# A change to a kernel

A Trainium2 kernel in Tile. Each change is traced through the code before it is run; then its result is given, and at the end why.

## The inputs

From the reference program:

~~~python
D_MODEL = 1024
BATCH = 1
SEQ = 256
DEPTH = 2
CHUNK = 64
Q_BLOCK = 128
MLA_HEADS = 8
MLA_NOPE = 64
MLA_ROPE = 32
MLA_V = 64
Q_LORA = 384
KV_LORA = 256
ROPE_THETA = 10000.0
SB_HEADS = 8
SB_DIM = 64
C_HEADS = 16
C_DIM = 64
LEFT_CHUNKS = 8
BAND = (LEFT_CHUNKS + 1) * CHUNK
REL_CLIP = 256
D_FF = -(-8 * D_MODEL // (3 * 256)) * 256
EVEN_IN = Q_LORA + KV_LORA + MLA_ROPE + 3 * SB_HEADS * SB_DIM
MIX_EVEN = MLA_HEADS * MLA_V + SB_HEADS * SB_DIM
MIX_ODD = C_HEADS * C_DIM
N_EVEN = (DEPTH + 1) // 2
N_ODD = DEPTH // 2
RMS_EPS = 1e-6
DEPTH_2 = 1
N_META = 16
D_CONV = D_MODEL
CONV_WIDTH = 31
N_HEADS = 8
HEAD_DIM = 128
N_KV_HEADS = 2
N_IDX_HEADS = 8
IDX_DIM = 64
TOPK_MAX = 256
D_FF_2 = 2816
FFN_CONV_WIDTH = 3
EPS = 1e-6
META_BONUS = 1e30
COLS = (
    2 * D_CONV,
    N_HEADS * HEAD_DIM,
    N_KV_HEADS * HEAD_DIM,
    N_KV_HEADS * HEAD_DIM,
    N_IDX_HEADS * IDX_DIM,
    IDX_DIM,
    N_IDX_HEADS,
    2 * D_MODEL,
)
D_IN_PROJ = sum(COLS)
def setup_inputs(seed=0):
    out = dict(first_inputs(seed))
    for name, value in second_inputs(seed + 1).items():
        if name != "x":
            out[name + "_2"] = value
    return out
def setup_inputs(seed=0):
    import zlib
    import numpy as np
    out = dict(_drawn_inputs(seed))
    spreads = {}
    factors = {'ev_g_cq': 5.797,
     'ev_g_ckv': 4.306,
     'od_rel_bias': 9.857,
     'conv_ln_g_2': 2.795,
     'conv_ln_b_2': 8.0,
     'conv_dw_b_2': 8.0,
     'ffn_dw_b_2': 8.0}
    for name, (base, spread) in spreads.items():
        noise = np.random.default_rng([zlib.crc32(name.encode()), seed]).standard_normal(out[name].shape)
        drawn = base * np.exp(spread * noise) if base else spread * noise
        out[name] = __import__('jax').numpy.asarray(drawn.astype(out[name].dtype))
    for name, factor in factors.items():
        out[name] = (out[name] * factor).astype(out[name].dtype)
    return out
~~~

## The kernel

This version passes the check below. Parts that the changes do not touch are left out, as marked.

~~~python
import math
from contextlib import ExitStack
import numpy as np
import concourse.bass as bass
import concourse.tile as tile
from concourse import mybir
from concourse._compat import with_exitstack
import concourse._compat as _compat
def _warn_once_fixed(msg, *args, **kwargs):
    kwargs.pop("level", None)
_compat.warn_once_per_call_stack = _warn_once_fixed
_compat.log.warn_once_per_call_stack = _warn_once_fixed
try:
    import concourse.bass as _b
    _b.log.warn_once_per_call_stack = _warn_once_fixed
except Exception:
    pass
F32 = mybir.dt.float32
F32R = mybir.dt.float32r
AF = mybir.ActivationFunctionType
OP = mybir.AluOpType
AX = mybir.AxisListType
PSUM = bass.MemoryType.PSUM
D = 1024
KT = 8
S = 256
NM = 16
T2 = S + NM
TQ = S + 2
Q0 = NM - 2
EPS = 1e-6
BIG = 1e30
DFF = 2816
CW = 31
CW_PAD = 32
TOPK = (S + NM) // 4
GATES = (3, 1)
WO = 4
def _cols(a, n):
    return np.arange(a, a + n)
def chunk_specs():
    specs = []
    def add(name, blocks):
        specs.append((name, blocks))
    def mt(name, w, l, cols, nk=8):
        add(name, [(w, l, k, cols) for k in range(nk)])
    def wide(name, w, l, cols, kts):
        add(name, [(w, l, k, cols) for k in kts])
# ... lines 49 to 74 left out
    def conv_tile(name):
        mt(name, "w_in_2", 0, _cols(1024 * (name[1] == "g") + 128 * int(name[2]), 128))
    def ffn(l):
        for g in range(12):
            if g < 11:
                for n in ("gate", "up"):
                    for m in (2 * g, 2 * g + 1):
                        mt(f"{n}{l}_{m}", "w_" + n, l, _cols(128 * m, 128))
            if g:
                for k in (2 * g - 2, 2 * g - 1):
                    wide(f"down{l}_{k}", "w_down", l, _cols(0, 1024), [k])
            if l == 1 and 11 - len(PRE) <= g < 11:
                conv_tile(PRE[g - 11 + len(PRE)])
# ... lines 88 to 111 left out
    def gate():
        m, i = gt.pop(0)
        mt(f"gt2{m}{i}", "w_in_2", 0, _cols(o_g + 1024 * m + 128 * i, 128))
    for i in range(2):
        mt(f"q2{i}", "w_in_2", 0, _cols(o_q + 128 * i, 128))
    for _ in range(GATES[0]):
# ... lines 118 to 122 left out
    for _ in range(GATES[1]):
        gate()
    def out_tiles(n, w, i0, i1):
        for i in range(i0, i1):
            mt(f"{n}{i}", w, 0, _cols(128 * i, 128))
# ... lines 128 to 142 left out
VECS = [
# ... lines 144 to 158 left out
NVEC = _o
NGAIN = 45
_CONST = {}
def _const_layout():
    o, split = 0, []
    for part in ((("ident", 128), ("e0", 2)),
                 (("tri", 128), ("dup32", 128), ("sbm", 384), ("mla", 384), ("qtab0", 256), ("qtab1", 256),
                  ("krtab", 256)),
                 (("perm128", 128), ("perm64", 128), ("dup64", 128), ("cos128", T2), ("sin128", T2),
                  ("cos64", T2), ("sin64", T2), ("kitab", T2), ("cm0", 256), ("cm1", 256), ("ext", 32), ("sel", 32))):
        split.append(o)
        for name, n in part:
            _CONST[name] = (o, n)
            o += n
    return o, split
NCONST, CSPLIT = _const_layout()
def const_array():
    c = np.zeros((128, NCONST), np.float32)
    def put(name, a):
        o, n = _CONST[name]
        c[:a.shape[0], o:o + n] = a
# ... lines 180 to 194 left out
    def rope(seq, dim):
        pos = np.arange(seq, dtype=np.float32)
        inv = np.float32(10000.0) ** (-np.arange(0, dim, 2, dtype=np.float32) / np.float32(dim))
        ang = (pos[:, None] * inv[None, :].astype(np.float32)).astype(np.float32)
        return np.cos(ang).T.astype(np.float32), np.sin(ang).T.astype(np.float32)
    def rope2(seq, dim):
        half = dim // 2
        pos = np.arange(seq, dtype=np.float32)
        inv = np.float32(10000.0) ** (-np.arange(half, dtype=np.float32) / np.float32(half))
        ang = (pos[:, None] * inv[None, :].astype(np.float32)).astype(np.float32)
        return np.cos(ang).T.astype(np.float32), np.sin(ang).T.astype(np.float32)
# ... lines 206 to 228 left out
def pack(inputs):
    a = {n: np.asarray(v) for n, v in inputs.items()}
    def lay(w, l):
        return a[w][l]
    parts = []
    for _, blocks in chunk_specs():
        chunk = np.concatenate([lay(w, l)[128 * k:128 * k + 128][:, cols] for w, l, k, cols in blocks], axis=1)
        parts.append(chunk.reshape(-1))
    wts = np.concatenate(parts)
    vec = np.zeros((128, NVEC), np.float32)
    for n, l, c in VECS:
        v = a[n] if l is None else a[n][l]
        vec[:, VOFF[n, l]:VOFF[n, l] + c] = v.reshape(c, 128).T
    o = VOFF["conv_dw_w_2"]
# ... lines 243 to 253 left out
    p = np.arange(128)
    for q0, c0, n in ((0, 0, 128), (128, 128, 256)):
        t, s = q0 + p[:, None], np.arange(n)[None, :]
        pi, ci = np.nonzero(s // 64 <= t // 64)
        band[pi, :, c0 + ci] = a["od_rel_bias"][0][:, (256 + t - s)[pi, ci]].T
    return {"wts": wts, "vec": vec, "xt": xt, "band": band, "cst": const_array()}
WARM = 6
HALVED = 3
SPLIT, STAGE, AHEAD, SPLIT_AHEAD = 5, 4, 3, 2
RL = 3
PCONV = (2, 3)
DELAY = 2
TAPS = (9, 3, 2, 5, 4, 5)
PRE = ("cg2", "ca2", "cg3", "ca3")
RAW = {"lat0", "pw20"} | {f"c{a}{i}" for i in range(2) for a in "ga"}
class Stream:
    def __init__(self, nc, wts, stage, split):
        self.nc, self.wts, self.stage, self.split = nc, wts, stage, split
        self.specs, self.i, self.off, self.q = chunk_specs(), 0, 0, []
        self.held, self.room = {}, None
        self.split_ahead = SPLIT_AHEAD
    def load(self, between=None):
        name, blocks = self.specs[self.i]
        n = sum(len(b[3]) for b in blocks)
        st = self.stage.tile([128, 1024], F32, name="wst")
        src = bass.AP(tensor=self.wts.tensor, offset=self.wts.offset + self.off, ap=[[n, 128], [1, n]])
        parts = [slice(0, n // 2), slice(n // 2, n)] if self.i < HALVED else [slice(0, n)]
        for c in parts:
            self.nc.sync.dma_start(st[:, c], src[:, c])
            if between:
                between.pop(0)()
        if name in PRE:
            self.held[name] = self.parted(st, parts, *self.room())
        else:
            self.q.append([name, st, parts, (st,) if name in RAW else None])
        self.i += 1
        self.off += 128 * n
    def parted(self, st, parts, h, l):
        for c in parts:
            self.last = self.nc.scalar.activation(h[:, c], st[:, c], AF.Copy).ins
            self.mark = self.nc.vector.tensor_sub(l[:, c], st[:, c], h[:, c].bitcast(F32)).ins
        return h, l
    def get(self, name):
        while self.i < len(self.specs) and len(self.q) <= AHEAD:
            self.load()
        for e in self.q[:self.split_ahead + 1]:
            if e[3] is None:
                h = self.split.tile([128, 1024], F32R, name="wh")
                l = self.split.tile([128, 1024], F32R, name="wl")
                e[3] = self.parted(e[1], e[2], h, l)
        if name in self.held:
            return self.held.pop(name)
        e = self.q.pop(0)
        assert e[0] == name, (e[0], name)
        return e[3]
@with_exitstack
def model_kernel(ctx, tc, wts, vec, xt, band, cst, out, dbg=None):
    nc = tc.nc
    V, A, G, PE = nc.vector, nc.scalar, nc.gpsimd, nc.tensor
    consts = ctx.enter_context(tc.tile_pool(name="consts", bufs=1))
    main = ctx.enter_context(tc.tile_pool(name="main", bufs=1))
    work = ctx.enter_context(tc.tile_pool(name="work", bufs=2))
    stage = ctx.enter_context(tc.tile_pool(name="stage", bufs=STAGE))
    split = ctx.enter_context(tc.tile_pool(name="split", bufs=SPLIT))
    psum = ctx.enter_context(tc.tile_pool(name="ps", bufs=1, space=PSUM))
    dram = ctx.enter_context(tc.tile_pool(name="dram", bufs=1, space=bass.MemoryType.DRAM))
    ws = Stream(nc, wts, stage, split)
    acts = {"set": None, "last": None, "first": None}
    def act(out_, in_, func, **kw):
        group = "ln_exp" if func in (AF.Ln, AF.Exp) else str(func)
        if group != acts["set"]:
            if acts["last"] is not None:
                with tc.issue_after(acts["last"]):
                    if group == "ln_exp":
                        first = A.preload_act_table_set("natural_log_exp_and_others")
                    else:
                        first = A.preload_act_table(func)
            else:
                first = A.preload_act_table_set("natural_log_exp_and_others")
            acts.update(set=group, first=first.ins)
        with tc.issue_after(acts["first"]):
            acts["last"] = A.activation(out_, in_, func, **kw).ins
    def f32(ap):
        return ap.bitcast(F32)
    X = main.tile([128, KT, T2], F32, name="X")
    vt = consts.tile([128, NVEC], F32, name="vt")
    cs = consts.tile([128, CSPLIT[1]], F32, name="cs")
    A.dma_start(vt[:, :NGAIN], vec[:, :NGAIN])
    def load_x(mp):
        ks = slice(2 * mp, 2 * mp + 2)
        nc.sync.dma_start(X[:, ks, NM:], xt[:, ks, NM:])
    load_x(0)
    ws.load([lambda: load_x(1), lambda: load_x(2)])
    load_x(3)
    here = {"all": (cs, 0)}
    def C(name, rows=128):
        o, n = _CONST[name]
        t, base = here["all" if o < CSPLIT[1] else "one" if o < CSPLIT[2] else "two"]
        return t[:rows, o - base:o - base + n]
    def vcol(name, l, i):
        o = VOFF[name, l] + i
        return vt[:, o:o + 1]
    mean = {}
    for n in (1024, 384, 256):
        mean[n] = consts.tile([128, 128], F32, name=f"mean{n}")
        G.memset(mean[n], 1.0 / n)
    eps = consts.tile([128, 1], F32, name="eps")
    G.memset(eps, EPS)
    ones = consts.tile([128, 128], F32, name="ones")
    G.memset(ones, 1.0)
    def bank(i, name):
        t = psum.tile([128, 512], F32, name=name, tag=f"bank{i}")
        return t
    class Rot:
        def __init__(self, banks):
            self.banks, self.i = banks, 0
        def __call__(self, name):
            self.i += 1
            return bank(self.banks[(self.i - 1) % len(self.banks)], name)
    def dump(name, ap):
        if dbg and name in dbg:
            nc.sync.dma_start(dbg[name], ap)
    def linear(ps, w, off, xs, first=True, last=True):
        n = len(xs)
        for i, x in enumerate(xs):
            o = off + 128 * i
            a, z = first and i == 0, last and i == n - 1
            if len(w) == 1:
                PE.matmul(ps, w[0][:, o:o + 128], x[2], start=a, stop=z)
                continue
            PE.matmul(ps, w[0][:, o:o + 128], x[0], start=a, stop=False)
            PE.matmul(ps, w[0][:, o:o + 128], x[1], start=False, stop=False)
            PE.matmul(ps, w[1][:, o:o + 128], x[0], start=False, stop=z)
    def mtile(ps, name, xs):
        linear(ps, ws.get(name), 0, xs)
    def token_major(ps, w, off, n, u, tok, first, last):
        wh, wl = w[0][:, off:off + n], w[1][:, off:off + n]
        xh, xl = u[0][:, tok:tok + 128], u[1][:, tok:tok + 128]
        PE.matmul(ps, xh, wh, start=first, stop=False)
        PE.matmul(ps, xh, wl, start=False, stop=False)
        PE.matmul(ps, xl, wh, start=False, stop=last)
    def kx(hl, c0, c1, kts=range(KT)):
        return [tuple(t[:, k, c0:c1] for t in hl) for k in kts]
    def newton(r, m, t, e):
        V.scalar_tensor_tensor(t, r, -0.5, r, op0=OP.mult, op1=OP.mult)
        V.scalar_tensor_tensor(t, m, e, t, op0=OP.add, op1=OP.mult)
        V.scalar_tensor_tensor(r, t, 1.5, r, op0=OP.add, op1=OP.mult)
    def rsqrt(r, m, t, e=EPS):
        act(t, m, AF.Ln, **({"bias": eps} if e else {}))
        act(r, t, AF.Exp, scale=-0.5)
        newton(r, m, t, e)
    def rstd(b, sq, n, T, name):
        ps = bank(b, "pst")
        for i, q in enumerate(sq):
            PE.matmul(ps[:, :T], mean[n], q, start=(i == 0), stop=(i == len(sq) - 1))
        r = work.tile([128, T2], F32, name=name, tag="rstd", bufs=3)
        t = work.tile([128, T2], F32, name="rt_", tag="rstd_t", bufs=2)
        rsqrt(r[:, :T], ps[:, :T], t[:, :T])
        return r
    def squares(src, c0, c1, kts, tree=True):
        n = c1 - c0
        tot, pieces = None, []
        for k in range(0, kts, 2):
            m = min(2, kts - k)
            sq = work.tile([128, 2, T2], F32, name="sq", bufs=3)
            A.activation(sq[:, :m, :n], src[:, k:k + m, c0:c1], AF.Square)
            pieces += [sq[:, i, :n] for i in range(m)]
            if tot is None:
                tot = sq
            elif tree:
                V.tensor_add(tot[:, :m, :n], tot[:, :m, :n], sq[:, :m, :n])
        return pieces[:2] if tree else pieces
    def new_u():
        uh = main.tile([128, KT, T2], F32R, name="uh")
        ul = main.tile([128, KT, T2], F32R, name="ul")
        return uh, ul
    def new_o():
        oh = main.tile([128, KT, T2], F32R, name="oh")
        ol = main.tile([128, KT, T2], F32R, name="ol")
        return oh, ol
    def split_to(h, l, src):
        A.activation(h, src, AF.Copy)
        V.tensor_sub(l, src, f32(h))
    def norm_input(gname, layer, c0=NM):
        u = new_u()
        def make(k):
            g = vcol(gname, layer, k)
            A.activation(u[0][:, k, c0:], X[:, k, c0:], AF.Copy, scale=g)
            V.scalar_tensor_tensor(u[1][:, k, c0:], X[:, k, c0:], g, f32(u[0][:, k, c0:]),
                                   op0=OP.mult, op1=OP.subtract)
        return u, make
    def token_cols(b, r, c0s, name):
        ps = bank(b, "ptc")
        for i, c in enumerate(c0s):
            PE.matmul(ps[:, i:i + 1], r[:, c:c + 128], C("e0")[:, 0:1], start=True, stop=True)
        rc = work.tile([128, 4], F32, name=name)
        V.tensor_copy(rc[:, :len(c0s)], ps[:, :len(c0s)])
        return rc
    def acc_mm(acc, w, m, x, first, last):
        own = m == 7 and len(acc) == 5
        a = acc[4][:, :S] if own else acc[m // 2][:, (m % 2) * S:(m % 2) * S + S]
        o = 128 * m
        kw = dict(skip_group_check=True)
        PE.matmul(a, w[0][:, o:o + 128], x[0], start=(first and (m % 2 == 0 or own)), stop=False, **kw)
        PE.matmul(a, w[0][:, o:o + 128], x[1], start=False, stop=False, **kw)
        PE.matmul(a, w[1][:, o:o + 128], x[0], start=False, stop=last, **kw)
    def accumulate(acc, name, x, first):
        w = ws.get(name)
        for m in range(KT):
            acc_mm(acc, w, m, x, first, False)
    def finish(acc, names, xs, post, fine=None):
        wl = [ws.get(n) for n in names]
        for mp in range(4):
            if fine and mp == 3:
                for m in (6, 7):
                    for i, (w, x) in enumerate(zip(wl, xs)):
                        acc_mm(acc, w, m, x, False, i == len(xs) - 1)
                    V.tensor_add(X[:, m, NM:], X[:, m, NM:], acc[m - 3][:, :S])
                    fine(m)
                break
            for i, (w, x) in enumerate(zip(wl, xs)):
                for m in (2 * mp, 2 * mp + 1):
                    acc_mm(acc, w, m, x, False, i == len(xs) - 1)
            x = X[:, 2 * mp:2 * mp + 2, NM:]
            V.tensor_add(x, x, acc[mp].rearrange("p (m t) -> p m t", m=2))
            post(mp)
    def both(make):
        def post(mp):
            make(2 * mp)
            make(2 * mp + 1)
        return post
    RNG = ((0, 128), (128, 384))
    def softmax(pool, ps, bias, rng, n, bufs=3):
        sc = pool.tile([128, n], F32, name="sc", bufs=bufs)
        st = pool.tile([128, 6], F32, name="st", bufs=6)
        for i, (c0, c1) in enumerate(rng):
            V.tensor_tensor_reduce(out=sc[:, c0:c1], in0=ps[:, c0:c1], in1=bias[:, c0:c1], scale=1.0,
                                   scalar=-3e38, op0=OP.add, op1=OP.max, accum_out=st[:, i:i + 1])
        V.tensor_scalar_mul(st[:, 2:4], st[:, 0:2], -1.0)
        pe = pool.tile([128, n], F32, name="pe", bufs=bufs)
        for i, (c0, c1) in enumerate(rng):
            act(pe[:, c0:c1], sc[:, c0:c1], AF.Exp, bias=st[:, 2 + i:3 + i], accum_out=st[:, 4 + i:5 + i])
        V.reciprocal(st[:, 0:2], st[:, 4:6])
        for i, (c0, c1) in enumerate(rng):
            A.activation(pe[:, c0:c1], pe[:, c0:c1], AF.Copy, scale=st[:, i:i + 1])
        return pe
    def pair_scores(pool, banks, ops, bias):
        ps = [bank(b, "psc") for b in banks]
        for hh in range(2):
            q, k = ops[hh]
            PE.matmul(ps[hh][:, 0:128], q[:, 0:128], k[:, 0:128], start=True, stop=True)
        for hh in range(2):
            q, k = ops[hh]
            PE.matmul(ps[hh][:, 128:384], q[:, 128:256], k, start=True, stop=True)
        return [softmax(pool, ps[hh], bias[hh], RNG, 384) for hh in range(2)]
    def pair_transpose(pool, banks, pes):
        out_ = []
        for hh in range(2):
# ... lines 512 to 514 left out
            ptt = pool.tile([128, 384], F32, name="ptt", bufs=3)
            if hh == 0:
                A.activation(ptt, pt[:, :384], AF.Copy)
            else:
                V.tensor_copy(ptt, pt[:, :384])
            out_.append(ptt)
        return out_
    def pair_values(po, v, j, wts_, dst, kt):
        kw = dict(skip_group_check=True)
        for c in range(2):
            for hh in range(2):
                rows = slice(64 * hh, 64 * hh + 64)
                vv = v[:, c, 128 * j + 64 * hh:128 * j + 64 * hh + 64]
                if c == 0:
                    PE.matmul(po[rows, 0:256], vv, wts_[hh][:, 0:256], start=True, stop=False, **kw)
                else:
                    PE.matmul(po[rows, 128:256], vv, wts_[hh][:, 256:384], start=False, stop=True, **kw)
        split_to(dst[0][:, kt, :S], dst[1][:, kt, :S], po[:, :S])
    def qk_factors(pool, r):
        rqk = pool.tile([128, 2, S], F32, name="rqk")
        A.activation(rqk[:, 0], r[:, :S], AF.Copy, scale=0.125)
        A.activation(rqk[:, 1], r[:, :S], AF.Copy)
        return rqk
    def pair_linear(pool, ps, n0, n1, xs, rqk):
        mtile(ps[:, 0:S], n0, xs)
        mtile(ps[:, S:2 * S], n1, xs)
        qk = pool.tile([128, 2, S], F32, name="qk", bufs=3)
        V.tensor_mul(qk, ps.rearrange("p (m t) -> p m t", m=2), rqk)
        return qk
    def layer0(pool, u, post):
        cb = pool.tile([128, CSPLIT[2] - CSPLIT[1]], F32, name="cb")
        here.update(one=(cb, CSPLIT[1]))
        xs = kx(u, NM, T2)
        lat = pool.tile([128, 5, S], F32, name="lat")
        psl = []
        for i in range(3):
            ps = bank(i, "plat")
            for m in range(2):
                mtile(ps[:, S * m:S * m + S], f"lat{2 * i + m}", xs)
            psl.append(ps)
            if i == 0:
                with tc.issue_after(ws.last):
                    sq = squares(X, NM, T2, KT)
                r = rstd(3, sq, 1024, S, "r")
                nc.sync.dma_start(cs, cst[:, :CSPLIT[1]])
            else:
                nc.sync.dma_start(*((cb, cst[:, CSPLIT[1]:CSPLIT[2]]), (vt[:, NGAIN:], vec[:, NGAIN:]))[i - 1])
        nc.sync.dma_start(X[:, :, :NM], xt[:, :, :NM])
        for i in range(5):
            V.tensor_mul(lat[:, i], psl[i // 2][:, S * (i % 2):S * (i % 2) + S], r[:, :S])
        krt = pool.tile([128, S], F32, name="krt")
# ... lines 566 to 568 left out
        lh = pool.tile([128, 5, S], F32R, name="lh")
        ll = pool.tile([128, 5, S], F32R, name="ll")
        psn = bank(0, "pstl")
        rl = pool.tile([128, 2, S], F32, name="rl")
        rt = pool.tile([128, 2, S], F32, name="rlt")
        for i, (k0, n) in enumerate(((0, 3), (3, 2))):
            sq = squares(lat[:, k0:k0 + n], 0, S, n)
            for c, q in enumerate(sq):
                PE.matmul(psn[:, S * i:S * i + S], mean[128 * n], q, start=(c == 0), stop=(c == 1))
        rsqrt(rl, psn.rearrange("p (m t) -> p m t", m=2), rt)
        for i in range(5):
            g = vcol("ev_g_cq", 0, i) if i < 3 else vcol("ev_g_ckv", 0, i - 3)
            V.scalar_tensor_tensor(lat[:, i], lat[:, i], g, rl[:, i // 3], op0=OP.mult, op1=OP.mult)
            split_to(lh[:, i], ll[:, i], lat[:, i])
        V.tensor_mul(krt, krt, C("krtab"))
        vb = pool.tile([128, 2, 512], F32, name="vb")
# ... lines 585 to 591 left out
        for t in range(2):
            A.activation(vb[:, t], psv[t], AF.Copy, scale=rc[:, t:t + 1])
        qa = pool.tile([128, 8, S], F32, name="qa")
        for i in range(4):
# ... lines 596 to 601 left out
        ka = pool.tile([128, 8, S], F32, name="ka")
# ... lines 603 to 608 left out
        va = pool.tile([128, 2, 512], F32, name="va")
# ... lines 610 to 623 left out
        QK, ZM, SP, PR, PO = {}, {}, {}, {}, {}
        def lin(j):
            QK[j] = pair_linear(pool, bank(0, "pqk"), f"qb{j}", f"kb{j}", xs, rqk)
        def sb_scores(j):
# ... lines 628 to 636 left out
            for hh in range(2):
                zm = pool.tile([128, 384], F32, name="zm", bufs=3)
                V.tensor_add(zm, pz[hh][:, :384], C("sbm"))
                ab = pool.tile([128, 384], F32, name="ab", bufs=2)
                A.activation(ab, zm, AF.Abs)
                act(ab, ab, AF.Exp, scale=-1.0)
                act(ab, ab, AF.Ln, bias=1.0)
                V.scalar_tensor_tensor(ab, zm, 0.0, ab, op0=OP.max, op1=OP.add)
                ZM[j].append(zm)
                SP[j].append(ab)
        def sb_sums(j):
            for hh in range(2):
                zm, sp = ZM[j][hh], SP[j][hh]
                pc = bank(1 + hh, "pc")
                kw = dict(skip_group_check=True)
                PE.matmul(pc[:, 0:256], C("tri"), sp[:, 0:256], start=True, stop=False, **kw)
                PE.matmul(pc[:, 128:256], ones, sp[:, 256:384], start=False, stop=True, **kw)
                PE.matmul(pc[:, 256:384], C("tri"), sp[:, 256:384], start=False, stop=True, **kw)
                V.tensor_sub(zm, zm, pc[:, :384])
                act(zm, zm, AF.Exp)
        def mla_scores(j):
            PR[j] = pair_scores(pool, (3, 4), [(qa[:, 2 * j + hh], ka[:, 2 * j + hh]) for hh in range(2)],
                                [C("mla")] * 2)
        acc = None
        lin(0)
        mla_scores(0)
        sb_scores(0)
        lin(1)
        for j in range(4):
            sb_sums(j)
            pt = pair_transpose(pool, (5, 6), PR[j])
            if j < 3:
                sb_scores(j + 1)
                mla_scores(j + 1)
            else:
                acc = [bank(b, "pacc") for b in (0, 3, 4, 1)]
                accumulate(acc, "evo0", kx(o, 0, S, [0])[0], True)
            po = bank(7, "po")
            pair_values(po[:, 0:256], vb, j, ZM[j], o, 4 + j)
# ... lines 676 to 678 left out
        for k in (1, 2, 4, 5, 6):
            accumulate(acc, f"evo{k}", kx(o, 0, S, [k])[0], False)
        finish(acc, ("evo3", "evo7"), kx(o, 0, S, (3, 7)), post)
    def ffn(pool, u, post, l, banks):
        xs = kx(u, NM, T2)
        rot = Rot(banks[:4])
        acc = None
        r = None
        pend = []
        def down(g, m):
            for i in range(2):
                accumulate(acc, f"down{l}_{2 * g + i}", kx(m, 0, S, [i])[0], g == 0 and i == 0)
        for g in range(11):
            pss = []
            for n in ("gate", "up"):
                ps = rot("pg")
                for m in range(2):
                    mtile(ps[:, S * m:S * m + S], f"{n}{l}_{2 * g + m}", xs)
                pss.append(ps.rearrange("p (m t) -> p m t", m=2))
                if g == 0 and n == "gate":
                    r = rstd(banks[4], squares(X, NM, T2, KT), 1024, S, "r")
                    rb = r[:, None, :S].to_broadcast([128, 2, S])
                    acc = [bank(b, "pacc") for b in banks[4:]]
            if pend:
                down(*pend.pop())
            s = pool.tile([128, 2, S], F32, name="fs", bufs=2)
            V.tensor_mul(s, pss[0], rb)
            act(s, s, AF.Silu)
            V.tensor_mul(s, s, pss[1])
            V.tensor_mul(s, s, rb)
            mh = pool.tile([128, 2, S], F32R, name="fh", bufs=2)
            ml = pool.tile([128, 2, S], F32R, name="fl", bufs=2)
            split_to(mh, ml, s)
            pend.append((g, (mh, ml)))
        g, m = pend.pop()
        finish(acc, (f"down{l}_20", f"down{l}_21"), kx(m, 0, S, range(2)), post)
    def layer1(pool, u, post):
        xs = kx(u, NM, T2)
        vv = pool.tile([128, 2, 1024], F32, name="vv")
        for n in range(2):
            psv = [bank((2, 5, 6, 7)[2 * n + t], "pvb") for t in range(2)]
            for i in range(4):
                w = ws.get(f"odv{n}_{i}")
                for kk in range(2):
                    k = 2 * i + kk
                    for t in range(2):
                        token_major(psv[t], w, 512 * kk, 512, (u[0][:, k], u[1][:, k]), NM + 128 * t,
                                    k == 0, k == 7)
            if n == 0:
                r = rstd(0, squares(X, NM, T2, KT), 1024, S, "r")
                rqk = qk_factors(pool, r)
                rc = token_cols(1, r, (0, 128), "rc")
            for t in range(2):
                A.activation(vv[:, t, 512 * n:512 * n + 512], psv[t], AF.Copy, scale=rc[:, t:t + 1])
        o = new_o()
        QK, PR = {}, {}
        def lin(j):
            QK[j] = pair_linear(pool, bank(j % 2, "pqk"), f"odq{j}", f"odk{j}", xs, rqk)
        def scores(j):
            bt = pool.tile([128, 2, 384], F32, name="bt", bufs=3)
            G.dma_start(bt, band[:, 2 * j:2 * j + 2, :])
            qk = QK[j]
            ops = [(qk[64 * hh:64 * hh + 64, 0], qk[64 * hh:64 * hh + 64, 1]) for hh in range(2)]
            PR[j] = pair_scores(pool, (2, 3), ops, [bt[:, hh] for hh in range(2)])
        lin(0)
        lin(1)
        scores(0)
        acc = None
        for j in range(8):
            pt = pair_transpose(pool, (4, 5), PR[j])
            if j + 1 < 8:
                scores(j + 1)
            else:
                accumulate(acc, "odo2", kx(o, 0, S, [2])[0], False)
            pair_values(bank(6, "po"), vv, j, pt, o, j)
            if j + 2 < 8:
                lin(j + 2)
            elif j == 6:
                acc = [bank(b, "pacc") for b in (0, 1, 7, 2)]
                for k in range(2):
                    accumulate(acc, f"odo{k}", kx(o, 0, S, [k])[0], k == 0)
        for k in range(3, 6):
            accumulate(acc, f"odo{k}", kx(o, 0, S, [k])[0], False)
        finish(acc, ("odo6", "odo7"), kx(o, 0, S, (6, 7)), post)
    def mixer2_input(pool):
        u32 = pool.tile([128, KT, T2], F32, name="u32")
        gg = consts.tile([128, KT], F32, name="gg")
        o1, o2 = VOFF["g_final", None], VOFF["mix_norm_g_2", 0]
        V.tensor_mul(gg, vt[:, o1:o1 + KT], vt[:, o2:o2 + KT])
        V.tensor_mul(u32[:, :, :NM], X[:, :, :NM], vt[:, o2:o2 + KT, None].to_broadcast([128, KT, NM]))
        def post(mp):
            for k in (2 * mp, 2 * mp + 1):
                A.activation(u32[:, k, NM:], X[:, k, NM:], AF.Copy, scale=gg[:, k:k + 1])
        return u32, post
    def mixer2_factors(pool):
        sq1 = squares(X, NM, T2, KT)
        tot = work.tile([128, 2, T2], F32, name="sqt", bufs=1)
        G.memset(tot[:, 1, :NM], 0.0)
        sm = work.tile([128, KT, NM], F32, name="sqm", bufs=1)
        A.activation(sm, X[:, :, :NM], AF.Square)
        V.tensor_reduce(tot[:, 0, :NM], sm.rearrange("p k t -> p t k"), axis=AX.X, op=OP.add)
        for k in range(KT):
            g = vcol("g_final", None, k)
            if k < 2:
                A.activation(tot[:, k, NM:], X[:, k, NM:], AF.Square, scale=g)
            else:
                sq = work.tile([128, 2, T2], F32, name="sq", bufs=3)
                A.activation(sq[:, 0, :S], X[:, k, NM:], AF.Square, scale=g)
                V.tensor_add(tot[:, k % 2, NM:], tot[:, k % 2, NM:], sq[:, 0, :S])
        ps1 = bank(7, "pst")
        for i, q in enumerate(sq1):
            PE.matmul(ps1[:, :S], mean[1024], q, start=(i == 0), stop=(i == 1))
        ps = bank(0, "pst2")
        for i in range(2):
            PE.matmul(ps[:, :T2], mean[1024], tot[:, i], start=(i == 0), stop=(i == 1))
        m2 = work.tile([128, T2], F32, name="m2", bufs=1)
        V.tensor_scalar_add(m2[:, :NM], ps[:, :NM], EPS)
        V.tensor_scalar(m2[:, NM:], ps1[:, :S], EPS, EPS, op0=OP.add, op1=OP.mult)
        V.tensor_add(m2[:, NM:], m2[:, NM:], ps[:, NM:T2])
        r = work.tile([128, T2], F32, name="r", tag="rstd", bufs=3)
        rsqrt(r, m2, tot[:, 1], 0.0)
        r1 = work.tile([128, T2], F32, name="r", tag="rstd", bufs=3)
        rsqrt(r1[:, :S], ps1[:, :S], tot[:, 0, :S])
        return r1, r
    def conv_weights(pool):
        got = {}
        for i in PCONV:
            d = pool.tile([128, 32, 32], F32, name=f"dg{i}")
            o = VOFF["conv_wq"] + 32 * i
            V.tensor_mul(d, C("sel")[:, None, :].to_broadcast([128, 32, 32]),
                         vt[:, o:o + 32, None].to_broadcast([128, 32, 32]))
            got[i] = d
        return got
    def mixer2(pool, u32, make_next, pre, diag, close_pre):
        u = new_u()
        xraw = [(None, None, u32[:, k]) for k in range(KT)]
        xs = kx(u, 0, T2)
        xq = kx(u, Q0, T2)
        rot = Rot((3, 4, 5, 6, 1, 2))
        LG = CW - 1 + T2
        gl = pool.tile([128, KT, LG + 2], F32, name="gl")
        G.memset(gl[:, :, :CW - 1], 0.0)
        G.memset(gl[:, :, LG:], 0.0)
        cv = pool.tile([128, KT, TQ], F32, name="cv")
        taps = []
        def conv_tap(i, j):
            o = VOFF["conv_dw_w_2"] + CW * i + j
            win = gl[:, i, Q0 + j:Q0 + j + TQ]
            if j == 0:
                A.activation(cv[:, i], win, AF.Identity, scale=vt[:, o:o + 1], bias=vcol("conv_dw_b_2", 0, i))
            else:
                V.scalar_tensor_tensor(cv[:, i], win, vt[:, o:o + 1], cv[:, i], op0=OP.mult, op1=OP.add)
        def run_taps(n):
            with tc.issue_after(ws.mark):
                for _ in range(min(n, len(taps))):
                    conv_tap(*taps.pop(0))
        def conv_spread(i):
            R = pre.tile([128, 4, TQ + 28], F32, name="cr", bufs=2)
            d = dram.tile([128, LG + 2], F32, name="cd", bufs=2)
            G.dma_start(d, gl[:, i])
            for s in range(4):
                G.dma_start(R[32 * s:32 * s + 32],
                            d[:, Q0 + s:Q0 + s + TQ + 28].rearrange("(g c) t -> c g t", g=4))
            def product():
                ps = bank(0, "pcv")
                for q in range(8):
                    for g in range(4):
                        PE.matmul(ps[32 * g:32 * g + 32, :TQ], diag[i][:, 4 * q + g], R[:, g, 4 * q:4 * q + TQ],
                                  start=(q == 0), stop=(q == 7), skip_group_check=True)
                A.activation(cv[:, i], ps[:, :TQ], AF.Identity, bias=vcol("conv_dw_b_2", 0, i))
            return product
        products, rest = [], []
        for i in range(8):
            if products and products[0][0] + DELAY <= i:
                products.pop(0)[1]()
            pg, pa = rot("pcg"), rot("pca")
            ws.split_ahead = 0 if i < 2 else SPLIT_AHEAD
            mtile(pg[:, :T2], f"cg{i}", xraw if i < 2 else xs)
            mtile(pa[:, :T2], f"ca{i}", xraw if i < 2 else xs)
            sg = pool.tile([128, T2], F32, name="sg", bufs=2)
            if i < 2:
                if i == 0:
                    r1, r = mixer2_factors(pool)
                    for k in range(0, KT, 2):
                        ks = slice(k, k + 2)
                        un = work.tile([128, 2, T2], F32, name="sq", bufs=3)
                        V.tensor_mul(un, u32[:, ks], r[:, None, :].to_broadcast([128, 2, T2]))
# ... lines 866 to 885 left out
        pool = late.enter_context(tc.tile_pool(name="late", bufs=1))
        o = new_o()
        kk2 = pool.tile([128, 2, T2], F32, name="kk2")
        v2 = pool.tile([128, 3, 264], F32, name="v2")
        gt = pool.tile([128, 2 * KT, TQ], F32, name="gt")
        gates = [(m, i) for m in (1, 0) for i in range(8)]
        def gate_halves(ps, sigmoid=False):
            m, i = gates.pop(0)
            w = ws.get(f"gt2{m}{i}")
            linear(ps[:, :TQ], w, 0, xq[:4], True, False)
            yield
            linear(ps[:, :TQ], w, 512, xq[4:], False, True)
            if sigmoid:
                act(gt[:, i + 8 - 8 * m], ps[:, :TQ], AF.Sigmoid)
            else:
                A.activation(gt[:, i + 8 - 8 * m], ps[:, :TQ], AF.Copy)
        def gate_tile(*a):
            for _ in gate_halves(*a):
                pass
        with tc.tile_pool(name="att2", bufs=1) as ap:
# ... lines 906 to 910 left out
        for _ in range(GATES[1]):
            gate_tile(rot("pgt"), True)
        xo = kx(o, 0, TQ)
        def wo_tile(j):
            ps = rot("pwo")
            mtile(ps[:, :TQ], f"wo2{j}", xo)
            V.tensor_mul(gt[:, j], gt[:, j], ps[:, :TQ])
            run_taps(TAPS[5])
# ... lines 919 to 960 left out
    def attention2(pool, u, xs, xq, tabs, kk2, v2, o, gates, gate_tile, gate_halves, run_taps):
        rot = Rot((3, 4, 5))
        rots = Rot((0,))
        def rope(ps, dst, d, c0, c1, b=None):
            n = c1 - c0
            t = pool.tile([128, T2], F32, name="rt", bufs=2)
            V.tensor_mul(t[:, :n], ps[:, :n], tabs[f"sin{d}"][:, c0:c1])
            t2 = pool.tile([128, T2], F32, name="rt2", bufs=2)
            V.tensor_mul(t2[:, :n], ps[:, :n], tabs[f"cos{d}"][:, c0:c1])
            def swap():
                pp = bank(b, "prot") if b is not None else rots("prot")
                PE.matmul(pp[:, :n], C(f"perm{d}"), t[:, :n], start=True, stop=True)
                V.tensor_add(dst, t2[:, :n], pp[:, :n])
            return swap
        qx = pool.tile([128, 8, 2], F32, name="qx")
        QH, PR, SW = {}, {}, {}
        def lin(h):
            ps = rot("pq2")
            mtile(ps[:, :TQ], f"q2{h}", xq)
            QH[h] = pool.tile([128, TQ], F32, name="qh", bufs=3)
            SW[h] = rope(ps, QH[h], 128, Q0, T2, 0)
        def keys(m):
            ps = rot("pk2")
            mtile(ps[:, :T2], f"k2{m}", xs)
            run_taps(TAPS[1])
            return rope(ps, kk2[:, m], 128, 0, T2)
# ... lines 987 to 996 left out
        wix = pool.tile([128, 2, 8], F32, name="wix")
        A.activation(wix, v2[:, 1:3, 256:264], AF.Copy, scale=float(8 ** -0.5))
        NB = 144 + T2
        kb = pool.tile([128, NB], F32, name="kb")
        with tc.tile_pool(name="index", bufs=1) as ip:
            choose_keys(ip, u, xs, rot, rots, rope, lin, keys, SW, tabs, wix, kb, gates, gate_tile, run_taps)
        with tc.tile_pool(name="heads", bufs=1) as hp:
            heads2(hp, rot, lin, QH, PR, SW, qx, kk2, v2, kb, o, gate_halves, run_taps)
    def choose_keys(pool, u, xs, rot, rots, rope, lin, keys, SW, tabs, wix, kb, gates, gate_tile, run_taps):
        ps = rot("pki")
        mtile(ps[:, :T2], "ki2", xs)
        kit = pool.tile([128, T2], F32, name="kit")
        V.tensor_mul(kit, ps[:, :T2], tabs["kitab"])
        ki = pool.tile([128, S], F32, name="ki")
        qi = pool.tile([128, 4, S], F32, name="qi")
        NI = S + 4
        isc = []
        rotx = Rot((1, 2, 6, 7))
        for t in range(2):
            nk = 128 * (t + 1)
            sc = pool.tile([128, NI], F32, name=f"isc{t}")
# ... lines 1018 to 1020 left out
        def queries(i):
            ps = rot("pqi")
            mtile(ps[:, :S], f"qi2{i}", kx(u, NM, T2))
            run_taps(TAPS[1])
            return rope(ps, qi[:, i], 64, NM, T2)
        def index_scores(hq, t):
# ... lines 1027 to 1034 left out
            for hh in range(2):
                rl = pool.tile([128, 512], F32, name="rl", bufs=RL)
# ... lines 1037 to 1061 left out
        mx = [pool.tile([128, 8], F32, name=f"mx{t}") for t in range(2)]
# ... lines 1063 to 1080 left out
    def heads2(pool, rot, lin, QH, PR, SW, qx, kk2, v2, kb, o, gate_halves, run_taps):
        ident = C("ident")
        NB = 144 + T2
        def scores(h):
            qh, g = QH[h], h // 4
            A.activation(qx[:, h], qh[:, 0:2], AF.Copy)
            ps = bank(1 + h % 2, "psc")
            PE.matmul(ps[:, 0:144], qh[:, 2:130], kk2[:, g, 0:144], start=True, stop=True)
            PE.matmul(ps[:, 144:NB], qh[:, 130:258], kk2[:, g], start=True, stop=True)
            PR[h] = softmax(pool, ps, kb, ((0, 144), (144, NB)), NB, 2)
        ex = pool.tile([8, 2, NM], F32, name="ex")
        es = pool.tile([8, 4, 2], F32, name="es")
        ext = pool.tile([NM, 16], F32, name="ext")
# ... lines 1094 to 1106 left out
        def meta_values():
            pt = bank(5, "ppt")
            for g in range(2):
                PE.transpose(pt[:NM, 8 * g:8 * g + 8], ex[:, g], C("ident", 8)[:, :8])
            V.tensor_copy(ext, pt[:NM, :16])
            po = bank(0, "po")
            for g in range(2):
                PE.matmul(po[:, 8 * g:8 * g + 8], v2[:NM, 0, 128 * g:128 * g + 128], ext[:, 8 * g:8 * g + 8],
                          start=True, stop=True)
            split_to(o[0][:, :, 0:2], o[1][:, :, 0:2], po[:, :16].rearrange("p (h q) -> p h q", q=2))
        scores(0)
        for h in range(8):
# ... lines 1119 to 1130 left out
            ptt = pool.tile([128, 384], F32, name="ptt", bufs=2)
            A.activation(ptt, pt[:, :384], AF.Copy)
            pmt = pool.tile([NM, S], F32, name="pmt", bufs=2)
# ... lines 1134 to 1139 left out
            po = bank(7, "po")
            vc = slice(128 * (h // 4), 128 * (h // 4) + 128)
            kw = dict(skip_group_check=True)
            PE.matmul(po[:, 0:256], v2[:, 1, vc], ptt[:, 0:256], start=True, stop=False, **kw)
            PE.matmul(po[:, 0:256], v2[:NM, 0, vc], pmt, start=False, stop=False, **kw)
            PE.matmul(po[:, 128:256], v2[:, 2, vc], ptt[:, 256:384], start=False, stop=True, **kw)
            split_to(o[0][:, h, 2:TQ], o[1][:, h, 2:TQ], po[:, :S])
            if h == 7:
                meta_values()
# ... lines 1149 to 1151 left out
    def ffn2(pool, u):
        xs = kx(u, Q0, T2)
        rot = Rot((3, 4, 5))
        acc = None
        ow = VOFF["ffn_dw_w_2"]
        pend = []
        def down(g, m):
            for i in range(2):
                accumulate(acc, f"dn2{2 * g + i}", kx(m, 0, S, [i])[0], g == 0 and i == 0)
        for g in range(11):
            mh = pool.tile([128, 2, S], F32R, name="fh", bufs=2)
            ml = pool.tile([128, 2, S], F32R, name="fl", bufs=2)
            for m in range(2):
                i = 2 * g + m
                us = []
                for ab in range(2):
                    ps = rot("pup")
                    mtile(ps[:, :TQ], f"up2{ab}{i}", xs)
                    if i == 0 and ab == 0:
                        r = rstd(0, squares(X, Q0, T2, KT), 1024, TQ, "r")
                        acc = [bank(b, "pacc") for b in (0, 1, 2, 7, 6)]
                    ch = i + 22 * ab
                    wc = [vt[:, ow + 3 * ch + j:ow + 3 * ch + j + 1] for j in range(3)]
                    t = pool.tile([128, TQ], F32, name=f"ft{ab}", bufs=2)
                    V.tensor_mul(t, ps[:, :TQ], r[:, :TQ])
                    c = pool.tile([128, S], F32, name=f"fc{ab}", bufs=2)
                    A.activation(c, t[:, 0:S], AF.Identity, scale=wc[0], bias=vcol("ffn_dw_b_2", 0, ch))
                    V.scalar_tensor_tensor(c, t[:, 1:S + 1], wc[1], c, op0=OP.mult, op1=OP.add)
                    V.scalar_tensor_tensor(c, t[:, 2:S + 2], wc[2], c, op0=OP.mult, op1=OP.add)
                    us.append(c)
                act(us[0], us[0], AF.Silu)
                V.tensor_mul(us[0], us[0], us[1])
                split_to(mh[:, m], ml[:, m], us[0])
            if pend:
                down(*pend.pop())
            pend.append((g, (mh, ml)))
        g, m = pend.pop()
        xg = main.tile([128, KT, T2], F32, name="oh")
        tot, last = [], []
        def gain(k0, k1):
            for k in range(k0, k1):
                A.activation(xg[:, k, :S], X[:, k, NM:], AF.Copy, scale=vcol("final_norm_g_2", None, k))
        def add(k0, n):
            sq = pool.tile([128, 2, S], F32, name="sqo", bufs=4)
            last.append(A.activation(sq[:, :n], X[:, k0:k0 + n, NM:], AF.Square).ins)
            if tot and n == 2:
                V.tensor_add(tot[0], tot[0], sq)
            tot.append(sq)
            if k0 < 4:
                gain(k0, k0 + n)
        finish(acc, ("dn220", "dn221"), kx(m, 0, S, range(2)), lambda mp: add(2 * mp, 2), lambda m: add(m, 1))
        with tc.issue_after(last[-1]):
            gain(4, KT)
        r = rstd(3, [tot[-2][:, 0], tot[-1][:, 0], tot[0][:, 0], tot[0][:, 1]], 1024, S, "r")
        for mp in range(4):
            y = pool.tile([128, 2, S], F32, name="y", bufs=4)
            V.tensor_mul(y, xg[:, 2 * mp:2 * mp + 2, :S], r[:, None, :S].to_broadcast([128, 2, S]))
            (nc.sync if mp % 2 == 0 else A).dma_start(out[:, 2 * mp:2 * mp + 2, :], y)
    def later(*a, **k):
        got = {}
        def make(kt):
            if not got:
                got["u"], got["make"] = norm_input(*a, **k)
            got["make"](kt)
        return got, make
    def pre_rooms(pool):
        oh, ol = (t.rearrange("p k t -> p (k t)") for t in new_o())
        for i in range(2):
            yield oh[:, 1024 * i:1024 * i + 1024], ol[:, 1024 * i:1024 * i + 1024]
        for i in range(len(PRE) - 2):
            yield [pool.tile([128, 1024], F32R, name=f"p{x}{i}") for x in "hl"]
    warm = bank(7, "warm")
    for _ in range(WARM):
        PE.matmul(warm[:, :128], ones, ones, start=True, stop=True)
    u = new_u() + (main.tile([128, KT, T2], F32, name="oh"),)
    for k in range(KT):
        g = vcol("g_mix", 0, k)
        if k % 2:
            V.tensor_scalar_mul(u[2][:, k, NM:], X[:, k, NM:], g)
        else:
            A.activation(u[2][:, k, NM:], X[:, k, NM:], AF.Copy, scale=g)
        split_to(u[0][:, k, NM:], u[1][:, k, NM:], u[2][:, k, NM:])
    nxt, make = later("g_ffn", 0)
    with tc.tile_pool(name="l0", bufs=1) as pool:
        layer0(pool, u, both(make))
    dump("h0", X)
    u = nxt["u"]
    nxt, make = later("g_mix", 1)
    with tc.tile_pool(name="f0", bufs=1) as pool:
        ffn(pool, u, both(make), 0, (2, 5, 6, 7, 0, 3, 4, 1))
    dump("h1", X)
    u = nxt["u"]
    nxt, make = later("g_ffn", 1)
    with tc.tile_pool(name="l1", bufs=1) as pool:
# ... lines 1246 to 1248 left out
    with tc.tile_pool(name="m2", bufs=1) as pool:
        got = {}
        def post(mp):
            if not got:
                got["u"], got["post"] = mixer2_input(pool)
            got["post"](mp)
        pre = ExitStack()
        ppool = pre.enter_context(tc.tile_pool(name="pre", bufs=1))
        cb = pool.tile([128, NCONST - CSPLIT[2]], F32, name="cb")
        G.dma_start(cb, cst[:, CSPLIT[2]:])
        here.update(two=(cb, CSPLIT[2]))
        diag = conv_weights(ppool)
        rooms = pre_rooms(ppool)
        ws.room = lambda: next(rooms)
        with tc.tile_pool(name="f1", bufs=1) as fpool:
            ffn(fpool, u, post, 1, (3, 4, 5, 6, 0, 1, 7, 2))
        dump("h3", X)
        u = mixer2(pool, got["u"], lambda: norm_input("ffn_norm_g_2", 0, Q0), ppool, diag, pre.close)
    dump("h4", X)
    with tc.tile_pool(name="f2", bufs=1) as pool:
        ffn2(pool, u)
def build(nc, tc, arrays, dbg=None):
    args = [nc.dram_tensor(f"in_{n}_dram", arrays[n].shape, F32, kind="ExternalInput").ap()
            for n in ("wts", "vec", "xt", "band", "cst")]
    o = nc.dram_tensor("out_0_dram", (128, KT, S), F32, kind="ExternalOutput").ap()
    d = {n: nc.dram_tensor("dbg_" + n, s, F32, kind="ExternalOutput").ap() for n, s in (dbg or {}).items()}
    model_kernel(tc, *args, o, dbg=d)
def kernel(**inputs):
    import concourse.bacc as _bacc
    from concourse.bass_utils import run_bass_kernel_spmd as _run
    arrays = pack(inputs)
    nc = _bacc.Bacc("TRN2", target_bir_lowering=False, num_devices=1)
    with tile.TileContext(nc) as tc:
        build(nc, tc, arrays)
    r = _run(nc, [{f"in_{n}_dram": a for n, a in arrays.items()}], core_ids=[0])
    got = r.results[0]["out_0_dram"]
    return np.ascontiguousarray(np.transpose(got, (2, 1, 0)).reshape(1, S, D))
~~~

## The check

Each version is built for the chip and then run in the instruction-level simulator with its race detector on. The run must end, and the outputs must be finite and agree with the reference within bounds. A version can fail by a data race, a semaphore race, a deadlock, NaN or inf, wrong values, a read of memory that it has not written, or a refusal by the build. The simulator fills memory that was never written with NaN and refuses most reads of bytes that still belong to an earlier tile. Tile gives a tile its slot at its first write; tiles of one tag take their slots in the order in which the code first writes them, while other ready work may be reordered; a deadlock over slots is found when the kernel is built. The race detector takes semaphore waits and drains, with what follows from them, as order. Queue order serves between TensorE's matmuls and transposes, except in the row-tile case below; on another engine it does not order a compute instruction's write after an earlier compute instruction's read, whatever the distance. It also counts as data races, when nothing orders them, two engines on one PSUM bank and 32-partition quadrant, reads included; two matmuls from different row tiles of one tiling mode into one bank and quadrant; and two Pool instructions in which different Q7 cores both read or both write the same 16 partitions, the cores being counted from each operand's start partition. A wait on an engine's compute instruction covers its earlier compute instructions. Most reads of SBUF or PSUM bytes last written under another tensor's name are refused, padding included.

## Change 1, to the kernel above

~~~diff
--- before.py
+++ after.py
@@ -454,8 +454,12 @@
         a = acc[4][:, :S] if own else acc[m // 2][:, (m % 2) * S:(m % 2) * S + S]
         o = 128 * m
         kw = dict(skip_group_check=True)
-        PE.matmul(a, w[0][:, o:o + 128], x[0], start=(first and (m % 2 == 0 or own)), stop=False, **kw)
-        PE.matmul(a, w[0][:, o:o + 128], x[1], start=False, stop=False, **kw)
+        st = (first and (m % 2 == 0 or own))
+        if len(x) == 3:
+            PE.matmul(a[:, None, :].to_broadcast([128, 2, S]), w[0][:, o:o + 128], x[2], start=st, stop=False, **kw)
+        else:
+            PE.matmul(a, w[0][:, o:o + 128], x[0], start=st, stop=False, **kw)
+            PE.matmul(a, w[0][:, o:o + 128], x[1], start=False, stop=False, **kw)
         PE.matmul(a, w[1][:, o:o + 128], x[0], start=False, stop=last, **kw)
     def accumulate(acc, name, x, first):
         w = ws.get(name)
@@ -687,7 +691,7 @@
         pend = []
         def down(g, m):
             for i in range(2):
-                accumulate(acc, f"down{l}_{2 * g + i}", kx(m, 0, S, [i])[0], g == 0 and i == 0)
+                accumulate(acc, f"down{l}_{2 * g + i}", kx(m[:2], 0, S, [i])[0] + (m[2][:, :, i],), g == 0 and i == 0)
         for g in range(11):
             pss = []
             for n in ("gate", "up"):
@@ -706,11 +710,12 @@
             act(s, s, AF.Silu)
             V.tensor_mul(s, s, pss[1])
             V.tensor_mul(s, s, rb)
-            mh = pool.tile([128, 2, S], F32R, name="fh", bufs=2)
-            ml = pool.tile([128, 2, S], F32R, name="fl", bufs=2)
+            mb = pool.tile([128, 2, 2, S], F32R, name="fhl", bufs=2)
+            mh, ml = mb[:, 0], mb[:, 1]
             split_to(mh, ml, s)
-            pend.append((g, (mh, ml)))
+            pend.append((g, (mh, ml, mb)))
         g, m = pend.pop()
+        m = m[:2]
         finish(acc, (f"down{l}_20", f"down{l}_21"), kx(m, 0, S, range(2)), post)
     def layer1(pool, u, post):
         xs = kx(u, NM, T2)
~~~

### Trace

1. The diff, hunk by hunk.
 - `acc_mm`: the start flag is named `st`. For a three-element `x`, one matmul replaces two. Its moving operand is `x[2]` and its output is `a[:, None, :].to_broadcast([128, 2, S])`, in the accumulator banks.
 - `down` in `ffn`: appends `m[2][:, :, i]` to the two-element tuple.
 - `ffn` tiles: tags "fh" and "fl" become one tag "fhl", `[128, 2, 2, S]` F32R, bufs=2, with `mh, ml = mb[:, 0], mb[:, 1]`.
 - `pend` carries `(mh, ml, mb)`, and the last group is cut back with `m = m[:2]`.

2. Space and slots. Before: two tags, each 2 x 256 x 4 = 2048 bytes per partition and two slots, 8192 bytes in all. After: one tag of 4096 bytes and two slots, again 8192. Nothing grows.
 Slot rotation: at g=0 `mb` takes slot 0 and at g=1 slot 1. At g=2 slot 0 is needed again, and its last readers are the matmuls of `down(0, ...)`. Those are written in trip g=1, under `if pend`, before the g=2 tile is first written. The same holds at g=10, whose slot was g=8's, read in trip 9. No wait points backwards, so there is no cycle over slots.

3. Who writes the bytes of `mb`? `split_to(mh, ml, s)` runs `A.activation(h, src, AF.Copy)` into `mb[:, 0]`, 2 x 256 elements, and `V.tensor_sub(l, src, f32(h))` into `mb[:, 1]`. Together they cover all 1024 elements, under the tile's own name. ScalarE writes one half and VectorE the other, which are disjoint. VectorE's read of the high half is a dependency that Tile tracks. No unwritten byte is reached.

4. Is the new moving operand shaped and ordered properly? `m[2][:, :, i]` on `[128, 2, 2, S]` keeps the hi/lo axis and picks k-tile i, giving `[128, 2, 256]` with an outer step of 512 elements. For i=0: hi at offset 0, lo at offset 512. For i=1: 256 and 768. It streams 512 columns, the most that one matmul may take. The partition axis is dim 0 and untouched. The high columns come first, then the low ones.

5. Other callers. `kx(m[:2], 0, S, [i])[0]` gives a two-tuple, so adding one element gives length 3. `evo`, `odo` and `ffn2`'s `dn2` calls pass two-tuples and take the else branch, identical to the old lines. `finish` gets `m[:2]`, so it also takes the else branch. For `len(x) == 3` the `wl` line still uses `x[0]`, the high part. No operand goes missing there.

6. The new output: what does the step-0 pattern name? `a` is 256 fp32 columns of one bank: for m=0 columns 0..255, for m=1 columns 256..511. The broadcast names those 256 columns twice within one instruction, 512 output elements on 256 addresses. The footprint is one bank, 1024 bytes, so there is no bank crossing and no row-tile change. Accesses by other engines are the same as before: the next reader is `finish`'s `tensor_add`, dependent on the matmuls. No new race is visible.

7. Does the second visit add to the first? The intended result is `wh*xh` placed, then `wh*xl` added at the same address.
 First trip, g=0, i=0, m=0: `first` is true and m % 2 == 0, so `st` is True. The Trainium skill's PSUM page says that a `first_mm` matmul clears the bits of the zero region and then sets the bits of the addressed elements "while overwriting Matmul output data directly". Under that rule each of the 512 output elements overwrites. Column 0 receives `wh*xh` from output element 0 and is then replaced by `wh*xl` from element 256. The large product is lost, and only the small remainder plus the later `wl*xh` survives.
 The same holds for m=2, 4 and 6 in their banks. ffn's `acc` has four banks (`banks[4:]`), so `own` is never true.

8. The odd halves and later trips. m=1 in the same trip has `st` False; its bits were cleared by m=0's start, and m=0 addressed only columns 0..255. If the bits are consulted element by element, the first visit overwrites and sets the bit and the second adds, which is right. Middle trip, g=5: bits set, and both visits add if each is handled in sequence. If instead an instruction's old values are read once and its results are stored by pattern, the second visit discards the first everywhere, and `wh*xh` is lost for all of the first 20 k-tiles. The printed lines do not show which form applies, and the Trainium skill does not say how a repeated PSUM address inside one matmul behaves without `first_mm`. Step 7's loss follows under either form of the starting write.

9. How large is the loss? Per layer, for m = 0, 2, 4 and 6, the hi product of k-tile 0, 128 of 2816 contraction rows, vanishes from X rows 0..127, 256..383 and so on. That is about 1/22 of the sum's terms, about 20% of its size by root-sum-square. It happens in both `ffn` calls. The kernel carries hi/lo splits and Newton steps, so it works to tight agreement, and the top-k key choice after layer 1 also feels such shifts. Values stay finite: nothing divides by a vanished quantity.

10. Can a refusal come first? The output is PSUM fp32, the dtype is legal, the free size is 512 and the moving shape matches. A builder check on a step of 0 in a matmul output is not shown by any printed line; it remains possible. Broadcast views appear in the passing code only as inputs (`rb`, `r[:, None, :]`), so they give no evidence for an output.

11. Forecast. Slots, written bytes, callers and ordering close. The starting matmul in step 7, by the stated overwrite rule, drops the main product on the first k-tile, and possibly on all of the first 20 if repeated addresses do not accumulate. The result would be finite and wrong. Chances against it: a model that clears the bits once and then accumulates per element would come out right, and a refusal of the repeated address by the build is the smaller alternative. Wrong values are the likeliest first failure.

Verdict before the run: it gives wrong values (chance of passing: 24 in 100).

### Result

The version was refused by the build.

~~~text
AssertionError: Matmult output 0 (pacc_1590): the access pattern [[512, 128], [0, 2], [1, 256]] ([step, count] pairs, steps in elements) names some elements more than once. No semaphore wait can go between two writes of one instruction, and bass does not define which of them stays (an accumulating DMA loses additions). Name each element once, or split the instruction into several, each waiting for the one before to complete.
  line 707, in ffn: down(*pend.pop())
  line 694, in down: accumulate(acc, f"down{l}_{2 * g + i}", kx(m[:2], 0, S, [i])[0] + (m[2][:, :, i],), g == 0 and i == 0)
  line 467, in accumulate: acc_mm(acc, w, m, x, first, False)
  line 459, in acc_mm: PE.matmul(a[:, None, :].to_broadcast([128, 2, S]), w[0][:, o:o + 128], x[2], start=st, stop=False, **kw)
~~~

## Why change 1 failed

Another version passed the same check. Against the failing version (the hunks that bear on the fault; 8 others are left out):

~~~diff
--- before.py
+++ after.py
@@ -454,12 +464,8 @@
         a = acc[4][:, :S] if own else acc[m // 2][:, (m % 2) * S:(m % 2) * S + S]
         o = 128 * m
         kw = dict(skip_group_check=True)
-        st = (first and (m % 2 == 0 or own))
-        if len(x) == 3:
-            PE.matmul(a[:, None, :].to_broadcast([128, 2, S]), w[0][:, o:o + 128], x[2], start=st, stop=False, **kw)
-        else:
-            PE.matmul(a, w[0][:, o:o + 128], x[0], start=st, stop=False, **kw)
-            PE.matmul(a, w[0][:, o:o + 128], x[1], start=False, stop=False, **kw)
+        PE.matmul(a, w[0][:, o:o + 128], x[0], start=(first and (m % 2 == 0 or own)), stop=False, **kw)
+        PE.matmul(a, w[0][:, o:o + 128], x[1], start=False, stop=False, **kw)
         PE.matmul(a, w[1][:, o:o + 128], x[0], start=False, stop=last, **kw)
     def accumulate(acc, name, x, first):
         w = ws.get(name)
@@ -691,7 +699,7 @@
         pend = []
         def down(g, m):
             for i in range(2):
-                accumulate(acc, f"down{l}_{2 * g + i}", kx(m[:2], 0, S, [i])[0] + (m[2][:, :, i],), g == 0 and i == 0)
+                accumulate(acc, f"down{l}_{2 * g + i}", kx(m, 0, S, [i])[0], g == 0 and i == 0)
         for g in range(11):
             pss = []
             for n in ("gate", "up"):
@@ -710,12 +718,11 @@
             act(s, s, AF.Silu)
             V.tensor_mul(s, s, pss[1])
             V.tensor_mul(s, s, rb)
-            mb = pool.tile([128, 2, 2, S], F32R, name="fhl", bufs=2)
-            mh, ml = mb[:, 0], mb[:, 1]
+            mh = pool.tile([128, 2, S], F32R, name="fh", bufs=2)
+            ml = pool.tile([128, 2, S], F32R, name="fl", bufs=2)
             split_to(mh, ml, s)
-            pend.append((g, (mh, ml, mb)))
+            pend.append((g, (mh, ml)))
         g, m = pend.pop()
-        m = m[:2]
         finish(acc, (f"down{l}_20", f"down{l}_21"), kx(m, 0, S, range(2)), post)
     def layer1(pool, u, post):
         xs = kx(u, NM, T2)
~~~

In `acc_mm` the output is `a[:, None, :].to_broadcast([128, 2, S])`. For `ffn`, `a` is 256 columns of a `pacc` bank, so the view is the printed pattern `[[512, 128], [0, 2], [1, 256]]`: the middle dim has step 0 and count 2. Per partition it makes 512 writes to 256 elements, so each element is named twice.

The rule comes from the message: one instruction's output must name each element once, since no wait can go between two of its writes and which one stays is undefined. The DMA page states the like rule for DMA destinations only.

The path opens when `down` appends `m[2][:, :, i]`, so `len(x) == 3`. `pend` is empty at g=0; the first `down(*pend.pop())` therefore runs in trip g=1, for group 0. Its first matmul, i=0 and m=0, is likely the refused one.

The repair returns `acc_mm` to two matmuls over the plain `a`, with `x[0]` and then `x[1]` with `start=False`. `down` passes two-tuples again, and `mh` and `ml` are separate tiles. That is a cure: the second product is added by its own instruction, and the PSUM page says matmuls complete in program order.

On a chip. The build refuses this version, so no program exists and nothing reaches a chip.

The trace in hindsight. Step 6 reached the place: "names those 256 columns twice within one instruction". Step 10 then let it go: "A builder check on a step of 0 in a matmul output is not shown by any printed line; it remains possible". A refusal was ranked as "the smaller alternative" behind a numerical argument.

Step 10 itself noted that the passing code uses broadcast views only as inputs (`rb`, `r[:, None, :]`). A repeated input is a broadcast read, but a repeated output leaves its result undefined. Step 6 had already counted the repeat, and the DMA rule against naming a destination element more than once was a reason to rate a refusal higher, though that rule names no build check.

Step 7's loss of `wh*xh` is not run, and step 8 itself found no page on repeated addresses without `first_mm`. Step 8's close, that the loss "follows under either form of the starting write", is unsupported: the message says that which write stays is not defined, and step 11 itself allows a model that clears the bits once and comes out right. Step 9 draws "tight agreement" from the hi/lo splits, though the check's bounds are not printed. The slot count, the 8192 bytes, the 20 k-tiles and the 1/22 share recount correctly.

To carry over. When a change gives a matmul's output a `to_broadcast` or step-0 view, count the elements that the output names: if any is named more than once, expect the build to refuse it, even though the passing code uses broadcast views as inputs (`rb`, `r[:, None, :]`).
